# A change to a kernel

A Trainium2 kernel in Tile. Each change is traced through the code before it is run; then its result is given, and at the end why.

## The inputs

From the reference program:

~~~python
D_MODEL = 1024
BATCH = 1
SEQ = 2048
DEPTH = 1
CHUNK = 64
HEAD_DIM = 64
N_HEADS_SB = 4
N_HEADS_CH = 8
CONV_CH = 256
CONV_WIDTH = 3
N_PREV_CHUNKS = 8
BAND = (N_PREV_CHUNKS + 1) * CHUNK
REL_CLIP = 128
Q_BLOCK = 128
D_SB = N_HEADS_SB * HEAD_DIM
D_CH = N_HEADS_CH * HEAD_DIM
D_MIX = D_SB + D_CH + CONV_CH
D_IN = 3 * D_SB + 3 * D_CH + 3 * CONV_CH
N_OUT_GROUPS = D_MIX // HEAD_DIM
D_FF = ((8 * D_MODEL // 3 + 255) // 256) * 256
EPS = 1e-6
kernel_name = "hybrid_stickbreak_chunkattn_shortconv_block"
_drawn_inputs = setup_inputs
def setup_inputs(seed: int = 0) -> dict:
    key = jax.random.key(seed)
    ks = jax.random.split(key, 14)
    f32 = jnp.float32
    def gain(k, n):
        return 1.0 + 0.02 * jax.random.normal(k, (DEPTH, n), f32)
    return {
        "x": jax.random.normal(ks[0], (BATCH, SEQ, D_MODEL), f32),
        "attn_norm_w": gain(ks[1], D_MODEL),
        "w_in": jax.random.normal(ks[2], (DEPTH, D_MODEL, D_IN), f32) * D_MODEL ** -0.5,
        "q_norm_w": gain(ks[3], HEAD_DIM),
        "k_norm_w": gain(ks[4], HEAD_DIM),
        "rel_bias": 0.1 * jax.random.normal(ks[5], (DEPTH, N_HEADS_CH, 2 * REL_CLIP + 1), f32),
        "conv_w": jax.random.normal(ks[6], (DEPTH, CONV_WIDTH, CONV_CH), f32) * CONV_WIDTH ** -0.5,
        "out_norm_w": gain(ks[7], D_MIX),
        "w_out": jax.random.normal(ks[8], (DEPTH, D_MIX, D_MODEL), f32) * D_MIX ** -0.5,
        "ffn_norm_w": gain(ks[9], D_MODEL),
        "w_gate": jax.random.normal(ks[10], (DEPTH, D_MODEL, D_FF), f32) * D_MODEL ** -0.5,
        "w_up": jax.random.normal(ks[11], (DEPTH, D_MODEL, D_FF), f32) * D_MODEL ** -0.5,
        "w_down": jax.random.normal(ks[12], (DEPTH, D_FF, D_MODEL), f32) * D_FF ** -0.5,
    }
def setup_inputs(seed=0):
    import zlib
    import numpy as np
    out = dict(_drawn_inputs(seed))
    spreads = {}
    factors = {'q_norm_w': 4.525,
     'k_norm_w': 5.723,
     'out_norm_w': 3.726,
     'ffn_norm_w': 5.106,
     'rel_bias': 3.528}
    for name, (base, spread) in spreads.items():
        noise = np.random.default_rng([zlib.crc32(name.encode()), seed]).standard_normal(out[name].shape)
        drawn = base * np.exp(spread * noise) if base else spread * noise
        out[name] = __import__('jax').numpy.asarray(drawn.astype(out[name].dtype))
    for name, factor in factors.items():
        out[name] = (out[name] * factor).astype(out[name].dtype)
    return out
~~~

## The kernel

This version passes the check below. Parts that the changes do not touch are left out, as marked.

~~~python
from contextlib import ExitStack
from itertools import chain, islice
import concourse.bass as bass
import concourse.tile as tile
from concourse import mybir
from concourse._compat import with_exitstack
from concourse.masks import make_identity
F32 = mybir.dt.float32
F32R = mybir.dt.float32r
F16 = mybir.dt.float16
BF16 = mybir.dt.bfloat16
I32 = mybir.dt.int32
# ... lines 13 to 15 left out
D = 1024
KT = D // 128
HD = 64
# ... lines 19 to 23 left out
GRP = 512
CW = 640
def run_all(steps):
    for _ in steps:
        pass
def f32(ap):
    return ap.bitcast(F32)
@with_exitstack
def trunk(ctx: ExitStack, tc: tile.TileContext, x, anw, w_in, qnw, knw, biasx, conv_w, onw, w_out,
          fnw, w_gate, w_up, w_down, out):
    nc = tc.nc
    NTOK = x.shape[0]
    NB = NTOK // 128
    NG = NTOK // GRP
    DFF = w_gate.shape[1]
    NF = DFF // 128
    HALVES = [list(range(NG - 1, NG // 2 - 1, -1)), list(range(NG // 2 - 1, -1, -1))]
    HT = NTOK // 2
    MUL = nc.vector
    SH_T = ("k c", dict(k=KT))
    SH_N = ("k c", dict(k=4))
# ... lines 45 to 52 stand in the diff
    ident = consts.tile([128, 128], F32, name="ident")
    make_identity(nc, ident)
    ones = consts.tile([128, 128], BF16, name="ones")
    nc.vector.memset(ones, 1.0)
    identb = consts.tile([128, 128], BF16, name="identb")
    make_identity(nc, identb)
    never = consts.tile([128, 128], BF16, name="never")
    nc.vector.memset(never, 0.0)
    nc.gpsimd.affine_select(out=never, in_=never, pattern=[[1, 128]], compare_op=ALU.is_gt, fill=NEVER,
                            base=0, channel_multiplier=-1)
    zero = consts.tile([128, 1], F32, name="zero")
    nc.vector.memset(zero, 0.0)
    nw = consts.tile([128, 2], F32, name="nw")
    cw = consts.tile([128, 2, 3], F32, name="cw")
    qks = consts.tile([128, 3], F32, name="qks")
    halo = consts.tile([128, 2, 2], F32, name="halo")
    nc.vector.memset(halo, 0.0)
    ydr = [dp.tile([128, D], F32, name=f"ydr{t}") for t in range(NB)]
    x1d = [dp.tile([128, D], F32, name=f"x1d{t}") for t in range(NB)]
    ynd = [dp.tile([128, D], F32, name=f"ynd{t}") for t in range(NB)]
    class Bank:
        rings = {}
        def __init__(self):
            self.done = False
            self.piece = running[0]
            self.force = None
# ... lines 79 to 86 left out
    def bank(name, bufs, cols=512):
        ring = Bank.rings.setdefault(name, [])
        if len(ring) == bufs:
            old = ring.pop(0)
            while not old.done:
                old.force() if old.force is not None else advance(old.piece)
        ring.append(Bank())
        return ps.tile([128, cols], F32, name=name, tag=name, bufs=bufs), ring[-1]
    def acc():
        return bank("acc", 2)
    def sc1():
        return bank("sc", 3)
    def tpb():
        return bank("tp", 2)
    def advance(p):
        before, running[0] = running[0], p
        wait = next(p[1], "over")
# ... lines 104 to 111 left out
    def small(n, name, dt=F32):
        return sp.tile([128, n], dt, name=name, tag=f"{name}{n}", bufs=4)
# ... lines 114 to 116 left out
        nc.vector.tensor_scalar(y.bitcast(I32), a.bitcast(I32), 1, None, op0=ALU.logical_shift_right)
# ... lines 118 to 133 left out
    w_gate_k = w_gate.rearrange("(k p) c -> p k c", p=128)
    w_up_k = w_up.rearrange("(k p) c -> p k c", p=128)
    C_QA, C_KA, C_VA = 0, 256, 512
    C_QB, C_KB, C_VB = 768, 768 + 512, 768 + 1024
    C_GB = 768 + 1536
    def block(key):
        def cols(w, k, c, n):
            return [(lambda v: v, w[:, k, c:c + n])]
        every = slice(0, KT)
        if key[0] == "qk":
            c = 128 * key[1]
            return SH_T, False, "a", [cols(w_in_k, every, C_KA + c, 128), cols(w_in_k, every, C_QA + c, 128)]
        if key[0] == "cx":
            c = C_GB + 128 * key[1]
# ... lines 148 to 155 stand in the diff
        if key[0] == "o":
            return SH_N, True, "o", [cols(w_out_k, k, 256 * key[1], 256) for k in ks]
        return SH_QK, True, "a", [
            [((lambda v, s=s: v[:, :, s, :]), w_in_k[:, k, c + 128 * key[1]:c + 128 * key[1] + 128])
             for s, c in enumerate((C_QB, C_KB))] for k in ks]
    wd = {}
    DS = {}
    INV = {}
    def descale(key, i):
        ds, one = DS[key]
        return ds[:, 0:1] if one else ds[:, i:i + 1]
    class Weights:
        def __init__(self, plan):
            self.plan = plan
            self.raw, self.ready, self.steps = {}, {}, {}
            self.at = 0
            self.paced = True
        def load(self, n):
            if n >= len(self.plan) or n in self.raw or n in self.ready or self.plan[n] in wd:
                return
            shape, one, gain, srcs = block(self.plan[n])
            tiles = []
            for unit in srcs:
                raw = wp.tile([128, D], F32, name="wr", tag="wr", bufs=4)
# ... lines 180 to 184 left out
        def split(self, n):
            if n >= len(self.plan) or n in self.ready:
                return
            key = self.plan[n]
            if key in wd and n not in self.raw:
                made = []
                for t in wd[key]:
                    w = wp.tile([128, 2, D], F16, name="w16", tag="w16")
# ... lines 193 to 197 left out
            shape, one, gain, srcs = block(key)
            tiles = self.raw.pop(n)
# ... lines 200 to 214 left out
            sc = small(2, "wsc")
# ... lines 216 to 221 left out
            ds = consts.tile([128, 2], F32, name=f"ds{len(DS)}")
# ... lines 223 to 226 left out
            wd[key] = [dp.tile([128, 2, D], F16, name=f"wd{len(wd)}_{i}") for i in range(m)]
            for i, raw in enumerate(tiles):
                yield 1.5
                w = wp.tile([128, 2, D], F16, name="w16", tag="w16")
# ... lines 231 to 235 left out
        def start(self, n, after=0.0):
# ... lines 237 to 239 left out
            else:
                run_all(self.steps[n])
        def more(self, n):
            after = next(self.steps[n], None)
            if after is not None:
                later(after, lambda: self.more(n))
        def get(self, key):
            n = self.at
            assert self.plan[n] == key, (key, self.plan[n])
            self.at += 1
            if n not in self.steps:
                self.steps[n] = self.split(n)
            run_all(self.steps[n])
            self.load(n + 1)
            self.start(n + 1, 2.0)
            self.load(n + 2)
# ... lines 256 to 268 stand in the diff
            hp.tile([128, KT, GRP], F16, name=f"hl{g % len(HALVES[0])}")
# ... lines 270 to 276 stand in the diff
                nc.tensor.transpose(p[:, k * 128:(k + 1) * 128], xn[:, c:c + 128], ident)
            def parts(pk=p.rearrange("p (k c) -> p k c", k=4), ks=ks):
                nc.scalar.copy(hh[:, ks, cs], pk)
                nc.vector.tensor_tensor(hl[:, ks, cs], pk, hh[:, ks, cs], ALU.subtract)
            parts = bk.read(parts)
            yield 0.45
            parts()
    GS = {}
    def gain_row(key):
        w = {"a": anw, "o": onw, "f": fnw}[key]
        gt = xp.tile([128, D], F32, name="gain", tag="gain", bufs=1)
        nc.sync.dma_start(gt, bass.AP(tensor=w.tensor, offset=w.offset, ap=[[0, 128], [1, D]]))
        if key not in GS:
            gs = consts.tile([128, 2], F32, name=f"gs{key}")
            m = small(1, "gm")
            nc.vector.tensor_reduce(m, gt, axis=AX.X, op=ALU.max, apply_absolute_value=True)
# ... lines 293 to 299 stand in the diff
            INV[key] = gs[:, 1:2]
        nc.vector.tensor_scalar(gt, gt, GS[key][:, 0:1], None, op0=ALU.mult)
        return gt
    def junk():
        return xp.tile([128, D], BF16, name="junk", tag="junk", bufs=1)
    def rms_rows(tiles, gain):
        a = small(2, "sa")
        for i, xt in enumerate(tiles):
            nc.scalar.activation(junk(), xt, AF.Square, accum_out=a[:, i:i + 1])
        yield 0.0
        nc.vector.tensor_scalar(a, a, -0.5 / D, -0.5 * EPS, op0=ALU.mult, op1=ALU.add)
        r = rsqrt(a, 2, "rr")
        for i, xt in enumerate(tiles):
            nc.vector.scalar_tensor_tensor(xt, xt, r[:, i:i + 1], gain, op0=ALU.mult, op1=ALU.mult)
        yield 0.0
    def mm3(o, sh, sl, mh, ml, n, cost=0.65):
        for k in range(n):
            nc.tensor.matmul(o, sh(k), mh(k), start=(k == 0), stop=False)
            nc.tensor.matmul(o, sh(k), ml(k), start=False, stop=False)
            nc.tensor.matmul(o, sl(k), mh(k), start=False, stop=(k == n - 1))
            yield cost
# ... lines 321 to 326 left out
    def where(g):
        return (0, (g - NG // 2) * GRP) if g >= NG // 2 else (1, g * GRP)
# ... lines 329 to 352 left out
    class Rows:
        def __init__(self, H, groups, fetch, norm=None):
            self.H, self.fetch, self.norm = H, fetch, norm
            self.todo = [(g, t) for g in groups for t in (0, 2)]
            self.made = set()
            self.got = {}
            self.patient = False
        def get(self, g, t):
            if (g, t) not in self.got:
                self.got[g, t] = [self.fetch(g, b) for b in (t, t + 1)]
            return self.got[g, t]
        def ahead(self):
            if self.todo:
                g, t = self.todo.pop(0)
                if t == 0:
                    self.H[g] = hcols(g)
                tiles = self.get(g, t)
                if t == 0:
                    self.get(g, 2)
                if self.norm is not None:
                    yield from self.norm(tiles)
                for b, xt in zip((t, t + 1), tiles):
                    yield from to_T(xt, *self.H[g], b)
                del self.got[g, t]
                self.made.add((g, t))
        def need(self, g, t):
            while (g, t) not in self.made:
                yield from self.ahead()
        def beside(self, steps):
            more = iter(()) if self.patient else self.ahead()
            self.patient = False
            for i, c in enumerate(steps):
                yield c
                if i % 4 == 3:
                    yield from islice(more, 1)
            yield from more
    def normed(key):
        gain = []
        def norm(tiles):
            if not gain:
                gain.append(gain_row(key))
            yield from rms_rows(tiles, gain[0])
        return norm
    def x_rows(H, groups):
        def fetch(g, b):
            xt = xp.tile([128, D], F32, name="xt", tag="xt")
            r0 = g * GRP + b * 128
            nc.sync.dma_start(xt, x[r0:r0 + 128, :])
            return xt
        return Rows(H, groups, fetch, normed("a"))
    def y_rows(H, groups):
        def fetch(g, b):
            yt = xp.tile([128, D], F32, name="yt", tag="xt")
            nc.sync.dma_start(yt, ynd[g * 4 + b])
            return yt
        return Rows(H, groups, fetch)
# ... lines 409 to 413 left out
    def proj_T(H, groups, u, use, between=None):
        wh, wl = u
        for g in groups:
            hh, hl = H[g]
            if between is not None and g == groups[-1]:
                yield from between()
            o, bk = acc()
            yield from mm3(o, lambda k: wh[:, k, :], lambda k: wl[:, k, :], lambda k: hh[:, k, :],
                           lambda k: hl[:, k, :], KT)
            behind(bk.read(lambda g=g, o=o: use(g, o)))
    def proj_N(H, groups, units, use, prep=None):
        for g in groups:
            hh, hl = H.get(g, (None, None))
            for t in range(0, 4, 2):
# ... lines 428 to 434 stand in the diff
                        lambda k: units[k // 4][1][:, k % 4], KT, 0.33)
                    for s, cs in ((s, slice((t + s) * 128, (t + s + 1) * 128)) for s in range(2)))
                yield from prep.beside(steps) if prep is not None else steps
                behind(bk.read(lambda g=g, t=t, o=o: use(g, t, o)))
    def put_parts(src, pair, g, d, scale):
        half, c = where(g)
        st = ap.tile([128, 2, 520], F16, name="st", tag="w2")[:, :, :GRP]
        nc.scalar.activation(st[:, 0, :], src, AF.Copy, scale=scale)
        nc.vector.scalar_tensor_tensor(st[:, 1, :], src, scale, st[:, 0, :], op0=ALU.mult, op1=ALU.subtract)
        for part in range(2):
            nc.sync.dma_start(d[pair, half, part][:, c:c + GRP], st[:, part, :])
    def v_block(H, groups, W, c0, head0, prep=None):
        units = W.get(("v", c0))
        if head0 not in VS:
            vs = consts.tile([128, 1], F32, name=f"vs{head0}")
# ... lines 450 to 452 left out
        def use(g, t, o):
            st = ap.tile([128, 2, 4, 2, HD], F16, name="vst", tag="vst")
# ... lines 455 to 463 left out
    def stick_qk(H, groups, W, pair):
        key = ("qk", pair)
# ... lines 466 to 475 left out
    def chunk_qk(H, groups, W, pair):
        units = W.get(("cqk", pair))
# ... lines 478 to 507 left out
    def conv_block(H, groups, W, b, between=None):
        HC = {}
        GB = {}
# ... lines 511 to 520 left out
            t1 = ap.tile([128, 520], F32, name="t1", tag="w2")
# ... lines 522 to 529 left out
            nc.vector.scalar_tensor_tensor(t1[:, :512], o, descale(("cb", b), 0), t1[:, :512],
                                           op0=ALU.mult, op1=ALU.mult)
# ... lines 532 to 545 left out
    def turned(src, n):
        wh = ap.tile([128, CW], F16, name="wth", tag="wth")
        wl = ap.tile([128, CW], F16, name="wtl", tag="wtl")
        parts = [(0, 3), (3, 5)] if n == 5 else [(0, n)]
        tps = []
        for b0, b1 in parts:
            tps.append(tpb())
            for b in range(b0, b1):
                nc.tensor.transpose(tps[-1][0][:, (b - b0) * 128:(b - b0 + 1) * 128],
                                    src[:, b * 128:(b + 1) * 128], ident)
        yield
        for (tp, bk), (b0, b1) in zip(tps, parts):
            nc.scalar.activation(wh[:, b0 * 128:b1 * 128], tp[:, :(b1 - b0) * 128], AF.Copy, scale=WSC)
        yield
        for (tp, bk), (b0, b1) in zip(tps, parts):
            bk.done = True
            s = slice(b0 * 128, b1 * 128)
            nc.vector.scalar_tensor_tensor(wl[:, s], tp[:, :(b1 - b0) * 128], WSC, wh[:, s], op0=ALU.mult,
                                           op1=ALU.subtract)
        return wh, wl
# ... lines 566 to 576 left out
    def put_y(T, head, av, f):
        av, bk = av
        yield
        bk.done = True
        u = ap.tile([128, 2 * HD], F32, name="yu", tag="yu")
        nc.scalar.activation(u, av, AF.Copy, scale=f)
        yield
        nc.gpsimd.tensor_tensor(u[:, :HD], u[:, :HD], u[:, HD:], ALU.add)
        nc.sync.dma_start(ydr[T][:, head * HD:(head + 1) * HD], u[:, :HD])
    def scores(Q, cols, K, k0, n, diagonal=False):
        q1, q2 = Q
        z, bk = sc1()
        kc = K[:, k0:k0 + n]
        nc.tensor.matmul(z[:, :n], q1[:, cols], kc, start=True, stop=False)
        if diagonal:
            nc.tensor.matmul(z[:, :128], identb, never, start=False, stop=False)
# ... lines 593 to 599 stand in the diff
            N = n * 128
            def steps():
                z, bk = scores(Q, cols, K, (b - k0) * 128, N, b == T)
                yield
                bk.done = True
                be = ap.tile([128, CW], F32, name="be", tag="be")
                if b == T:
                    state["re"] = ap.tile([128, NB * 128 + 8], F32, name="re", tag="re")
                    nc.gpsimd.memset(state["re"][:, 0:1], 1.0)
                e = state["re"][:, (b - T) * 128:(b - T) * 128 + N + 1]
                re = e[:, 1:N + 1]
                nc.scalar.activation(re, z, AF.Sigmoid, scale=ZS[head // 2][:, 1:2])
                nc.scalar.activation(be[:, :N], z, AF.Sigmoid, scale=ZS[head // 2][:, 0:1])
# ... lines 613 to 621 left out
                av = state["av"]
# ... lines 623 to 631 left out
    def chunk_tile(T, head, K, k0, Q, V, cols, bias):
        n = min(5, NB - T)
        c0 = (T - k0) * 128
        def steps():
            s = ap.tile([128, CW], F32, name="s", tag="be")
            parts = [(0, 320), (320, 320)] if n == 5 else [(0, n * 128)]
# ... lines 638 to 662 left out
    def attend(half, groups, head):
        k0 = min(groups) * 4
        stick = head < 4
        more = 0 if half == 0 else (HT if stick else 512)
        K = ap.tile([128, HT + more], F16, name="k", tag="k")
        V = ap.tile([128, (HT + more) // 128, 2, HD], F16, name="v", tag="v")
        rows = slice(head % 2 * 64, head % 2 * 64 + 64)
# ... lines 670 to 683 left out
        for g in groups:
# ... lines 685 to 692 left out
            for t in range(3, -1, -1):
                T = g * 4 + t
                cols = slice(t * 128, (t + 1) * 128)
# ... lines 696 to 699 left out
    def y_fetch(T):
        yt = xp.tile([128, D], F32, name="yt", tag="xt")
        nc.sync.dma_start(yt, ydr[T])
        return yt
    def y_norm(T, yt, gain, tmp):
        a = small(16, "ya")
        for i in range(2):
            sq = tmp()[:, :512]
            nc.scalar.activation(sq, yt[:, i * 512:(i + 1) * 512], AF.Square)
            nc.vector.reduce_sum(a[:, 8 * i:8 * i + 8], sq.rearrange("p (n d) -> p n d", d=HD), axis=AX.X)
        nc.vector.tensor_scalar(a, a, -0.5 / HD, -0.5 * EPS, op0=ALU.mult, op1=ALU.add)
        r = rsqrt(a, 16, "yr")
        yv = yt.rearrange("p (n d) -> p n d", d=HD)
        nc.vector.tensor_tensor(yv, yv, r[:, :, None].to_broadcast([128, 16, HD]), ALU.mult)
        nc.gpsimd.tensor_tensor(yt, yt, gain, ALU.mult)
        nc.sync.dma_start(ynd[T], yt)
    def y_norms(half):
        assert traced[half] == 0, (half, traced)
        groups = HALVES[half]
        gain = gain_row("o")
        for i, g in enumerate(groups):
            for t in range(4):
                def start(T=g * 4 + t):
# ... lines 723 to 729 stand in the diff
                units = W.get(("o", cb))
                def use(g, t, o, cb=cb, cc=cc):
                    xs = xp.tile([128, 2, 256], F32, name="xs", tag="xs", bufs=2)
                    T = g * 4 + t
                    nc.sync.dma_start(xs, x[T * 128:T * 128 + 256, cc].rearrange("(b p) c -> p b c", p=128))
                    nc.vector.scalar_tensor_tensor(xs, o.rearrange("p (b c) -> p b c", b=2),
                                                   descale(("o", cb), 0), xs, op0=ALU.mult, op1=ALU.add)
# ... lines 737 to 763 stand in the diff
                rows[0].patient = True
            yield from v_block(H[half], groups, W, C_VA, 0, rows[half])
            if half == 0:
                late_consts()
            yield from stick_qk(H[half], groups, W, 0)
            later(8.0, lambda half=half: done.add((half, 0)))
            yield from stick_qk(H[half], groups, W, 1)
            later(8.0, lambda half=half: done.add((half, 1)))
            yield from conv_block(H[half], groups, W, 0)
            for p in range(4):
                if half == 1 and p == 0:
                    y_norms(0)
                if p % 2 == 0:
                    yield from v_block(H[half], groups, W, C_VB + 128 * p, 4 + 2 * p)
# ... lines 778 to 796 stand in the diff
        start = 3.6 * ng + 4 * unit
        whole = 3.6 * ng + 24 * unit
        src = fill()
        def run(upto):
            while clock[0] < upto:
                c = next(src, None)
                if c is None:
                    while waiting:
                        waiting.pop(0)[1]()
                    return False
                clock[0] += c
                while waiting and waiting[0][0] <= clock[0]:
                    waiting.pop(0)[1]()
            return True
        def count(half):
            bl = [NB - 4 * g - t for g in HALVES[half] for t in range(4)]
# ... lines 813 to 827 left out
        for half, groups in enumerate(HALVES):
            pieces, blocks = count(half)
# ... lines 830 to 833 left out
            for head in range(12):
                need = (half, head // 2 if head < 4 else 2 + (head - 4) // 2)
                while need not in done:
                    run(clock[0] + 0.5)
                for p in attend(half, groups, head):
                    if origin is None:
                        origin = clock[0]
                        step = (ends[half] - origin + BLK * blocks) / pieces
                    at += 1
                    spent += BLK * p[1]
                    stage(p[0], half, max(0.0, origin + at * step - spent - clock[0]))
        while line:
            beat(1.0)
        run(1e9)
        stream.paced = False
    with tc.tile_pool(name="ap", bufs=1) as ap0:
        class _Pool:
            BUFS = dict(k=2, q=4, be=5, re=2, w2=8, wth=3, wtl=3, v=2, vst=1, yu=2, bias=2)
            def tile(self, shape, dt, name, tag):
                return ap0.tile(shape, dt, name=name, tag=tag, bufs=self.BUFS[tag])
        ap = _Pool()
# ... lines 855 to 941 stand in the diff
    from concourse.bass_utils import run_bass_kernel_spmd as _run
    arrays = layout(inputs)
    nc = _bacc.Bacc("TRN2", target_bir_lowering=False, num_devices=1)
    args = [nc.dram_tensor(n, a.shape, mybir.dt.from_np(a.dtype), kind="ExternalInput").ap()
            for n, a in arrays.items()]
    shape = arrays["in_x"].shape
    args.append(nc.dram_tensor("out_0", shape, F32, kind="ExternalOutput").ap())
    with tile.TileContext(nc) as tc:
        trunk(tc, *args)
    r = _run(nc, [arrays], core_ids=[0])
# ... lines 952 to 964 left out
~~~

## The check

Each version is built for the chip and then run in the instruction-level simulator with its race detector on. The run must end, and the outputs must be finite and agree with the reference within bounds. A version can fail by a data race, a semaphore race, a deadlock, NaN or inf, wrong values, a read of memory that it has not written, or a refusal by the build. The simulator fills memory that was never written with NaN and refuses most reads of bytes that still belong to an earlier tile. Tile gives a tile its slot at its first write; tiles of one tag take their slots in the order in which the code first writes them, while other ready work may be reordered; a deadlock over slots is found when the kernel is built. The race detector takes semaphore waits and drains, with what follows from them, as order. Queue order serves between TensorE's matmuls and transposes, except in the row-tile case below; on another engine it does not order a compute instruction's write after an earlier compute instruction's read, whatever the distance. It also counts as data races, when nothing orders them, two engines on one PSUM bank and 32-partition quadrant, reads included; two matmuls from different row tiles of one tiling mode into one bank and quadrant; and two Pool instructions in which different Q7 cores both read or both write the same 16 partitions, the cores being counted from each operand's start partition. A wait on an engine's compute instruction covers its earlier compute instructions. Most reads of SBUF or PSUM bytes last written under another tensor's name are refused, padding included.

## Change 1, to the kernel above

~~~diff
--- before.py
+++ after.py
@@ -45,8 +45,8 @@
     SH_QK = ("k s c", dict(k=4, s=2))
     consts = ctx.enter_context(tc.tile_pool(name="consts", bufs=1))
     hp = ctx.enter_context(tc.tile_pool(name="hp", bufs=1))
-    wp = ctx.enter_context(tc.tile_pool(name="wp", bufs=8))
-    xp = ctx.enter_context(tc.tile_pool(name="xp", bufs=6))
+    wp = ctx.enter_context(tc.tile_pool(name="wp", bufs=4))
+    xp = ctx.enter_context(tc.tile_pool(name="xp", bufs=4))
     sp = ctx.enter_context(tc.tile_pool(name="sp", bufs=4))
     dp = ctx.enter_context(tc.tile_pool(name="dp", bufs=1, space=bass.MemoryType.DRAM))
     ps = ctx.enter_context(tc.tile_pool(name="ps", bufs=1, space=bass.MemoryType.PSUM))
@@ -148,8 +148,6 @@
             return SH_T, False, "a", [cols(w_in_k, every, c + 256, 128), cols(w_in_k, every, c + 512, 128)]
         if key[0] == "cb":
             return SH_T, False, "a", [cols(w_in_k, every, C_GB + 128 * key[1], 128)]
-        if key[0] == "gu":
-            return SH_T, False, "f", [cols(w, every, 128 * key[1], 128) for w in (w_gate_k, w_up_k)]
         ks = [slice(4 * i, 4 * i + 4) for i in range(2)]
         if key[0] == "v":
             return SH_N, True, "a", [cols(w_in_k, k, key[1], 256) for k in ks]
@@ -256,13 +254,13 @@
             shape = SH_T if block(key)[0] is SH_T else SH_N
             v = f"p ({shape[0]}) -> p {shape[0]}"
             return [tuple(w[:, j, :].rearrange(v, **shape[1]) for j in range(2)) for w in self.ready.pop(n)]
-    def load_down(f, low):
+    def load_down(f):
         raw = wp.tile([128, D], F32, name="wr", tag="wr", bufs=4)
         nc.sync.dma_start(raw, w_down[f * 128:(f + 1) * 128, :])
-        hi = wp.tile([128, D], F32R, name="wh", tag="w16")
+        hi = fp.tile([128, D], F32R, name="wh", tag="dw", bufs=4)
         nc.scalar.copy(hi, raw)
-        lo = wp.tile([128, D], F32R, name="wl", tag="w16")
-        low.tensor_tensor(lo, raw, f32(hi), ALU.subtract)
+        lo = fp.tile([128, D], F32R, name="wl", tag="dw", bufs=4)
+        nc.vector.tensor_tensor(lo, raw, f32(hi), ALU.subtract)
         return hi, lo
     def hcols(g):
         return hp.tile([128, KT, GRP], F16, name=f"hh{g % len(HALVES[0])}"), \
@@ -270,7 +268,7 @@
     def to_T(xn, hh, hl, t):
         cs = slice(t * 128, (t + 1) * 128)
         for i in range(2):
-            p, bk = sc1()
+            p, bk = sc1() if stream.paced else tpb()
             ks = slice(4 * i, 4 * i + 4)
             for k in range(4):
                 c = (4 * i + k) * 128
@@ -293,7 +291,7 @@
             nc.vector.tensor_scalar(m, m, 1e-30, None, op0=ALU.max)
             t = gs[:, 0:1].bitcast(I32)
             nc.vector.tensor_scalar(t, m.bitcast(I32), 23, None, op0=ALU.logical_shift_right)
-            nc.vector.tensor_scalar(t, t, -1.0, float(2 * 127 + 9), op0=ALU.mult, op1=ALU.add)
+            nc.vector.tensor_scalar(t, t, -1.0, float(2 * 127 + (7 if key == "f" else 9)), op0=ALU.mult, op1=ALU.add)
             nc.vector.tensor_scalar(t, t, 23, None, op0=ALU.logical_shift_left)
             nc.vector.reciprocal(gs[:, 1:2], gs[:, 0:1])
             GS[key] = gs
@@ -428,7 +426,7 @@
                 if prep is not None:
                     yield from prep.need(g, t)
                     hh, hl = H[g]
-                o, bk = acc()
+                o, bk = acc() if stream.paced else bank("av", 1)
                 steps = chain.from_iterable(
                     mm3(o[:, s * 256:(s + 1) * 256], lambda k, cs=cs: hh[:, k, cs],
                         lambda k, cs=cs: hl[:, k, cs], lambda k: units[k // 4][0][:, k % 4],
@@ -593,7 +591,8 @@
         nc.tensor.matmul(z[:, :n], q2[:, cols], kc, start=False, stop=True)
         return z[:, :n], bk
     def open_av():
-        return bank("av", 1, 2 * HD)
+        t, bk = bank("av", 1)
+        return t[:, :2 * HD], bk
     def stick_tile(T, head, K, k0, Q, V, cols):
         state = {}
         def piece(b, n):
@@ -723,7 +722,7 @@
                     yt = y_fetch(T)
                     later(5.0, lambda: y_norm(T, yt, gain, lambda: ap.tile([128, 520], F32, name="ysq", tag="w2")))
                 later(6.0 * (4 * i + t), start)
-    def out_proj(H, groups, W, prep, rows):
+    def out_proj(H, groups, W, prep):
         for g in groups:
             for cb in range(4):
                 cc = slice(cb * 256, (cb + 1) * 256)
@@ -737,27 +736,156 @@
                     for b in range(2):
                         nc.sync.dma_start(x1d[T + b][:, cc], xs[:, b, :])
                 yield from proj_N(H, [g], units, use, prep if cb == 0 else None)
-                if g == groups[-1] and cb in (1, 2) and len(groups) > 1:
-                    yield from rows.ahead()
-    def ffn_rows(H, groups):
-        def fetch(g, b):
-            xt = xp.tile([128, D], F32, name="xf", tag="xt")
-            last_row[where(g)[0]] = nc.sync.dma_start(xt, x1d[g * 4 + b])
-            return xt
-        return Rows(H, groups, fetch, normed("f"))
-    HF = [{}, {}]
-    last_row = [None, None]
-    frows = [ffn_rows(HF[i], groups) for i, groups in enumerate(HALVES)]
+    BS = {}
+    def operands(g, tmp, turn):
+        hh, hl = hcols(g)
+        i = g % len(HALVES[0])
+        bx = (hp if i else fp).tile([128, 3, 2, 4, 256], F16, name=f"bx{i}", tag=f"bx{i}", bufs=1)
+        hv, lv = (h.rearrange("p k c -> p (k c)").rearrange("p (o j k c) -> p o j k c", o=2, j=2, k=4)
+                  for h in (hh, hl))
+        B = [hv[:, 0], hv[:, 1], lv[:, 0], lv[:, 1], bx[:, 0], bx[:, 1], bx[:, 2]]
+        normf = normed("f")
+        tiles = {}
+        def fetch(t):
+            for b in (t, t + 2):
+                tiles[b] = xp.tile([128, D], F32, name="xf", tag="xt")
+                nc.sync.dma_start(tiles[b], x1d[g * 4 + b])
+        fetch(0)
+        yield 0.0
+        for t in range(2):
+            cs = slice(t * 128, (t + 1) * 128)
+            if t == 0:
+                fetch(1)
+            yield from normf([tiles[t], tiles[t + 2]])
+            def turned(xn, i):
+                p, bk = turn()
+                bk.done = True
+                for k in range(4):
+                    c = (4 * i + k) * 128
+                    nc.tensor.transpose(p[:, k * 128:(k + 1) * 128], xn[:, c:c + 128], ident)
+                f = tmp()
+                nc.scalar.copy(f, p)
+                return f
+            def parts(o, f):
+                fv = f.rearrange("p (k c) -> p k c", k=4)
+                nc.scalar.copy(B[o][:, 0, :, cs], fv)
+                nc.gpsimd.tensor_tensor(B[o][:, 1, :, cs], fv, B[o][:, 0, :, cs], ALU.subtract)
+            def less(a, b):
+                f = tmp()
+                nc.vector.tensor_tensor(f, a, b, ALU.subtract)
+                return f
+            b11 = turned(tiles[t], 0)
+            yield 0.45
+            parts(0, b11)
+            b12 = turned(tiles[t + 2], 0)
+            yield 0.45
+            t1 = less(b12, b11)
+            parts(2, t1)
+            b22 = turned(tiles[t + 2], 1)
+            yield 0.45
+            parts(6, b22)
+            t3 = less(b22, b12)
+            parts(4, t3)
+            t2 = less(b22, t1)
+            parts(1, t2)
+            b21 = turned(tiles[t], 1)
+            yield 0.45
+            parts(3, b21)
+            parts(5, less(b21, t2))
+        BS[g] = B
+    UD = {}
+    UW = {}
+    UR = {}
+    srcs_u = (w_gate_k, w_up_k)
+    def unit_load(p, i):
+        UR[p, i] = raws = []
+        for f in (2 * p, 2 * p + 1):
+            raw = wp.tile([128, D], F32, name="wr", tag="wr", bufs=4)
+            nc.sync.dma_start(raw.rearrange("p (k c) -> p k c", k=KT), srcs_u[i][:, :, 128 * f:128 * f + 128])
+            raws.append(raw)
+    def unit_norm(p, i):
+        ss = small(2, "ws", BF16)
+        for j, raw in enumerate(UR[p, i]):
+            with nc.allow_low_precision(reason="a bound, to a factor of two"):
+                nc.scalar.activation(junk(), raw, AF.Square, accum_out=ss[:, j:j + 1])
+        return ss
+    def unit_scale(p, i, ss):
+        o, bk = bank("av", 1) if not stream.paced else tpb()
+        bk.done = True
+        for j in range(2):
+            nc.tensor.matmul(o[:, 0:1], ones, ss[:, j:j + 1], start=j == 0, stop=j == 1)
+        t = small(1, "wt")
+        sc = consts.tile([128, 1], F32, name=f"us{p}_{i}")
+        ds = consts.tile([128, 1], F32, name=f"ud{p}_{i}")
+        nc.vector.tensor_scalar(t.bitcast(I32), o[:, 0:1].bitcast(I32), 24, None, op0=ALU.logical_shift_right)
+        nc.vector.tensor_scalar(t.bitcast(I32), t.bitcast(I32), -1.0, 203.0, op0=ALU.mult, op1=ALU.add)
+        nc.vector.tensor_scalar(sc.bitcast(I32), t.bitcast(I32), 23, None, op0=ALU.logical_shift_left)
+        nc.vector.reciprocal(ds, sc)
+        nc.vector.tensor_scalar(ds, ds, INV["f"], None, op0=ALU.mult)
+        UD[p, i] = sc, ds
+    def unit_tiles():
+        return (fp.tile([128, 4, 2, 512], F16, name="wa", tag="wa", bufs=2),
+                fp.tile([128, 3, 2, 512], F16, name="wb", tag="wb", bufs=2))
+    def unit_make(p, i):
+        r1, r2 = UR.pop((p, i))
+        sc = UD[p, i][0]
+        wa, wb = unit_tiles()
+        for r in (r1, r2):
+            nc.scalar.activation(r, r, AF.Copy, scale=sc)
+        a11, a12, a21, a22 = r1[:, :512], r1[:, 512:], r2[:, :512], r2[:, 512:]
+        def parts(dst, f):
+            nc.scalar.copy(dst[:, 0, :], f)
+            nc.gpsimd.tensor_tensor(dst[:, 1, :], f, dst[:, 0, :], ALU.subtract)
+        def made(op, a, b):
+            f = fp.tile([128, 512], F32, name="S", tag="S", bufs=4)
+            nc.vector.tensor_tensor(f, a, b, op)
+            return f
+        parts(wa[:, 0], a11)
+        s1 = made(ALU.add, a21, a22)
+        s2 = made(ALU.subtract, s1, a11)
+        parts(wa[:, 1], s2)
+        parts(wa[:, 2], s1)
+        parts(wa[:, 3], a12)
+        parts(wb[:, 0], made(ALU.subtract, a11, a21))
+        parts(wb[:, 1], a22)
+        parts(wb[:, 2], made(ALU.subtract, a12, s2))
+        UW[p, i] = wd["u", p, i] = [dp.tile([128, n, 2, 512], F16, name=f"u{p}_{i}{n}") for n in (4, 3)]
+        for w, t in zip((wa, wb), UW[p, i]):
+            nc.sync.dma_start(t, w)
+        return wa, wb
+    def unit_fetch(p, i):
+        wa, wb = unit_tiles()
+        for w, t in zip((wa, wb), UW[p, i]):
+            nc.sync.dma_start(w, t)
+        return wa, wb
     waiting = []
     clock = [0.0]
     done = set()
     def later(after, what):
         waiting.append((clock[0] + after, what))
         waiting.sort(key=lambda w: w[0])
+    def beside_of(steps, more, every=8):
+        for n, c in enumerate(steps):
+            yield c
+            if n % every == every - 1:
+                yield from islice(more, 1)
+        yield from more
+    def unit_first():
+        for u in ((0, 0), (0, 1)):
+            unit_load(*u)
+        yield 0.0
+        yield 0.0
+        ss = [unit_norm(*u) for u in ((0, 0), (0, 1))]
+        yield 0.0
+        yield 0.0
+        for u, v in zip(((0, 0), (0, 1)), ss):
+            unit_scale(*u, v)
     def fill():
         H = [{}, {}, {}]
         W = stream
         rows = [x_rows(H[0], HALVES[0]), x_rows(H[1], HALVES[1]), y_rows(H[2], HALVES[0])]
+        first = HALVES[0][0]
+        half_tile = lambda: ap.tile([128, 520], F32, name="bt", tag="w2")[:, :512]
         for half, groups in enumerate(HALVES):
             if half == 0:
                 yield from rows[0].ahead()
@@ -778,19 +906,13 @@
                 yield from chunk_qk(H[half], groups, W, p)
                 later(20.0, lambda p=p, half=half: done.add((half, 2 + p)))
             yield from conv_block(H[half], groups, W, 1, rows[half + 1].ahead)
-        yield from out_proj(H[2], HALVES[0], W, rows[2], frows[0])
+        yield from out_proj(H[2], HALVES[0][:1], W, rows[2])
+        yield from beside_of(out_proj(H[2], HALVES[0][1:], W, rows[2]), chain(
+            operands(first, half_tile, sc1), unit_first()))
     HALF = [("v", C_VA), ("qk", 0), ("qk", 1), ("cx", 0), ("cb", 0), ("v", C_VB), ("cqk", 0), ("cqk", 1),
             ("v", C_VB + 256), ("cqk", 2), ("cqk", 3), ("cx", 1), ("cb", 1)]
     OUT = [("o", cb) for cb in range(4)]
-    FFN = [("gu", f) for f in range(NF)]
-    stream = Weights(HALF * 2 + OUT * len(HALVES[0]) + FFN + OUT * len(HALVES[1]) + FFN)
-    def hidden(u, h):
-        (wh, wl), (hh, hl) = u, h
-        o, bk = acc()
-        bk.done = True
-        yield from mm3(o, lambda k: wh[:, k, :], lambda k: wl[:, k, :], lambda k: hh[:, k, :],
-                       lambda k: hl[:, k, :], KT)
-        return o
+    stream = Weights(HALF * 2 + OUT * NG)
     def weave():
         ng = len(HALVES[0])
         unit = 5.2 * ng
@@ -855,87 +977,190 @@
         with tc.manual_schedule(engines={mybir.EngineType.PE}):
             weave()
     fp = ctx.enter_context(tc.tile_pool(name="fp", bufs=1))
-    def ffn(half, groups):
-        X1 = {}
-        H = HF[half]
-        def product(u, g):
-            steps = hidden(u, H[g])
-            while True:
-                try:
-                    next(steps)
-                except StopIteration as e:
-                    return e.value
-        def silu(f, o):
-            sg = fp.tile([128, GRP], F32, name="sg", tag="sg", bufs=3)
-            nc.scalar.activation(sg, o, AF.Silu, scale=descale(("gu", f), 0))
-            return sg
-        def gated(f, sg, o):
-            nc.vector.scalar_tensor_tensor(sg, o, descale(("gu", f), 1), sg, op0=ALU.mult, op1=ALU.mult)
-            gh = fp.tile([128, GRP], F32R, name="gh", tag="gh", bufs=8)
-            gl = fp.tile([128, GRP], F32R, name="gl", tag="gl", bufs=8)
-            nc.scalar.copy(gh, sg)
-            nc.vector.tensor_tensor(gl, sg, f32(gh), ALU.subtract)
-            return gh, gl
-        def down(fs, G, W):
-            for g in groups:
-                for t in range(4):
-                    cs = slice(t * 128, (t + 1) * 128)
-                    for c in range(2):
-                        cc = slice(c * 512, (c + 1) * 512)
-                        o, bk = sc1()
-                        bk.done = True
-                        for i, f in enumerate(fs):
-                            gh, gl = G[f][g]
-                            wh, wl = W[f]
-                            st, en = i == 0, i == len(fs) - 1
-                            nc.tensor.matmul(o, gh[:, cs], wh[:, cc], start=st, stop=False)
-                            nc.tensor.matmul(o, gh[:, cs], wl[:, cc], start=False, stop=False)
-                            nc.tensor.matmul(o, gl[:, cs], wh[:, cc], start=False, stop=en)
-                        x1 = X1[g * 4 + t][:, cc]
-                        nc.vector.tensor_tensor(x1, o, x1, ALU.add)
-        sets = [list(range(i, min(i + 2, NF))) for i in range(0, NF, 2)]
-        prev = None
-        blocks = [g * 4 + t for g in HALVES[1] for t in range(4)]
-        ygain = []
-        for fs in sets:
-            G = {f: {} for f in fs}
-            if half == 0 and prev is not None and blocks:
-                T = blocks.pop(0)
-                if not ygain:
-                    ygain.append(gain_row("o"))
-                y_norm(T, y_fetch(T), ygain[0], lambda: fp.tile([128, GRP], F32, name="ysq", tag="sg", bufs=3))
-            if prev is None:
-                u, v = [stream.get(("gu", f)) for f in fs]
-                gate = {}
-                for g in groups:
-                    run_all(frows[half].need(g, 2))
-                    G[fs[0]][g] = gated(fs[0], silu(fs[0], product(u[0], g)), product(u[1], g))
-                    gate[g] = silu(fs[1], product(v[0], g))
-                for g in groups:
-                    G[fs[1]][g] = gated(fs[1], gate[g], product(v[1], g))
-                with tc.issue_after(last_row[half].ins):
-                    for g in groups:
-                        for t in range(4):
-                            x1 = fp.tile([128, D], F32, name="x1", tag="x1", bufs=8)
-                            nc.sync.dma_start(x1, x1d[g * 4 + t])
-                            X1[g * 4 + t] = x1
+    NP = NF // 2
+    order = [g for groups in HALVES for g in groups]
+    units = [(g, p, i) for g in order for p in range(NP) for i in range(2)]
+    def product(o, A, B):
+        for k in range(4):
+            ks = slice(k * 128, (k + 1) * 128)
+            ah, al = A[:, 0, ks], A[:, 1, ks]
+            bh, bl = B[:, 0, k, :], B[:, 1, k, :]
+            nc.tensor.matmul(o, ah, bh, start=k == 0, stop=False)
+            nc.tensor.matmul(o, ah, bl, start=False, stop=False)
+            nc.tensor.matmul(o, al, bh, start=False, stop=k == 3)
+    def q(name, bufs):
+        return fp.tile([128, 256], F32, name=name, tag=name, bufs=bufs)
+    SG = {}
+    G = {}
+    class Unit:
+        def __init__(self, g, p, i, w):
+            self.key = g, p, i
+            self.A = [w[0][:, o] for o in range(4)] + [w[1][:, o] for o in range(3)]
+        def got(self, f, t, c):
+            g, p, i = self.key
+            ds = UD[p, i][1]
+            if i == 0:
+                if (g, p) not in SG:
+                    SG[g, p] = [fp.tile([128, 512], F32, name="sg", tag="sg", bufs=2) for _ in range(2)]
+            sg = SG[g, p][f][:, t * 256:(t + 1) * 256]
+            if i == 0:
+                nc.scalar.activation(sg, c, AF.Silu, scale=ds)
             else:
-                for f in fs:
-                    u = stream.get(("gu", f))
-                    for g in groups:
-                        G[f][g] = gated(f, silu(f, product(u[0], g)), product(u[1], g))
-                down(prev[0], prev[1], {f: load_down(f, nc.vector) for f in prev[0]})
-            prev = (fs, G)
-        down(prev[0], prev[1], {f: load_down(f, nc.vector) for f in prev[0]})
-        for g in groups:
+                nc.vector.scalar_tensor_tensor(sg, sg, ds, c, op0=ALU.mult, op1=ALU.mult)
+        def mul(self, n, where):
+            o, bk = where()
+            bk.done = True
+            product(o[:, :256], self.A[n], BS[self.key[0]][n])
+            return o[:, :256]
+        def a1(self):
+            o = self.mul(0, acc)
+            self.s1 = q("s1", 2)
+            nc.scalar.copy(self.s1, o)
+        def a2(self):
+            o = self.mul(1, sc1)
+            self.u2 = q("u2", 1)
+            nc.vector.tensor_tensor(self.u2, o, self.s1, ALU.add)
+        def a3(self):
+            o = self.mul(4, sc1)
+            self.u3 = q("u3", 1)
+            nc.vector.tensor_tensor(self.u3, o, self.u2, ALU.add)
+        def a4(self):
+            self.c_of(self.mul(3, acc), self.s1, 0, 0)
+        def a5(self):
+            o = self.mul(2, sc1)
+            self.c_of(o, self.u3, 1, 1)
+            nc.vector.tensor_tensor(self.u2, o, self.u2, ALU.add)
+        def c_of(self, o, u, f, t):
+            c = q("c", 2)
+            nc.vector.tensor_tensor(c, o, u, ALU.add)
+            self.got(f, t, c)
+        def b1(self):
+            self.c_of(self.mul(5, sc1), self.u3, 1, 0)
+        def b2(self):
+            self.c_of(self.mul(6, sc1), self.u2, 0, 1)
+            g, p, i = self.key
+            if i == 1:
+                G[g, p] = []
+                for sg in SG.pop((g, p)):
+                    gh = fp.tile([128, GRP], F32R, name="gh", tag="gh", bufs=2)
+                    gl = fp.tile([128, GRP], F32R, name="gl", tag="gl", bufs=2)
+                    nc.scalar.copy(gh, sg)
+                    nc.vector.tensor_tensor(gl, sg, f32(gh), ALU.subtract)
+                    G[g, p].append((gh, gl))
+    X1 = {}
+    DW = {}
+    def x1_load(g):
+        X1[g] = []
+        for t in range(4):
+            x1 = fp.tile([128, D], F32, name="x1", tag="x1", bufs=4)
+            nc.sync.dma_start(x1, x1d[g * 4 + t])
+            X1[g].append(x1)
+    def down(g, p, ts):
+        for t in ts:
+            cs = slice(t * 128, (t + 1) * 128)
+            for c in range(2):
+                cc = slice(c * 512, (c + 1) * 512)
+                o, bk = tpb()
+                bk.done = True
+                for j, ((gh, gl), (wh, wl)) in enumerate(zip(G[g, p], DW[g, p])):
+                    nc.tensor.matmul(o, gh[:, cs], wh[:, cc], start=j == 0, stop=False)
+                    nc.tensor.matmul(o, gh[:, cs], wl[:, cc], start=False, stop=False)
+                    nc.tensor.matmul(o, gl[:, cs], wh[:, cc], start=False, stop=j == 1)
+                x1 = X1[g][t][:, cc]
+                nc.vector.tensor_tensor(x1, o, x1, ALU.add)
+    def s_tile():
+        return fp.tile([128, 512], F32, name="S", tag="S", bufs=4)
+    def y_side():
+        gain = gain_row("o")
+        for g in HALVES[1]:
             for t in range(4):
                 T = g * 4 + t
-                nc.sync.dma_start(out[T * 128:(T + 1) * 128, :], X1[T])
-    ffn(0, HALVES[0])
-    groups = HALVES[1]
-    H = {}
-    run_all(out_proj(H, groups, stream, y_rows(H, groups), frows[1]))
-    ffn(1, groups)
+                yt = y_fetch(T)
+                yield
+                yield
+                y_norm(T, yt, gain, lambda: fp.tile([128, 512], F32, name="ysq", tag="S", bufs=4))
+                yield
+    def proj_side(g):
+        H = {}
+        yield from out_proj(H, [g], stream, y_rows(H, [g]))
+    def operands_side(g):
+        yield from operands(g, s_tile, tpb)
+    second = HALVES[1]
+    sides = {}
+    for n, g in enumerate(order):
+        steps = []
+        if n == 0:
+            steps.append(y_side())
+        if n + 1 < len(order):
+            nxt = order[n + 1]
+            if nxt in second:
+                steps.append(proj_side(nxt))
+            steps.append(operands_side(nxt))
+        sides[g] = chain.from_iterable(steps)
+    def run_side(g, n):
+        for _ in islice(sides[g], n):
+            pass
+    def ffn():
+        run = {}
+        norms = {}
+        made = {}
+        made[units[0]] = unit_make(0, 0)
+        made[units[1]] = unit_make(0, 1)
+        for n in (2, 3):
+            if n < len(units):
+                unit_load(*units[n][1:])
+        x1_load(order[0])
+        last = None
+        n1 = 2 * NP
+        for n, u in enumerate(units):
+            g, p, i = u
+            new = n < n1 - 2
+            if new and units[n + 2] not in norms:
+                norms[n + 2] = unit_norm(*units[n + 2][1:])
+            if g not in BS:
+                run_all(sides[units[n - 1][0]])
+            U = Unit(g, p, i, made.pop(u))
+            U.a1()
+            if last is not None:
+                last.b1()
+                last.b2()
+            U.a2()
+            per = 3 if n >= n1 else 2
+            run_side(g, per)
+            U.a3()
+            run_side(g, per)
+            U.a4()
+            if new:
+                unit_scale(*units[n + 2][1:], norms.pop(n + 2))
+            if n + 2 < len(units):
+                nu = units[n + 2]
+                made[nu] = unit_make(*nu[1:]) if new else unit_fetch(*nu[1:])
+            if n + 4 < n1:
+                unit_load(*units[n + 4][1:])
+            prev = (g, p - 1) if p else (order[order.index(g) - 1], NP - 1)
+            if prev in G:
+                down(*prev, (0, 1) if i == 0 else (2, 3))
+            if i == 1:
+                if prev in G:
+                    del G[prev], DW[prev]
+                    if p == 0:
+                        for t in range(4):
+                            T = prev[0] * 4 + t
+                            nc.sync.dma_start(out[T * 128:(T + 1) * 128, :], X1[prev[0]][t])
+                        x1_load(g)
+                DW[g, p] = [load_down(f) for f in (2 * p, 2 * p + 1)]
+            U.a5()
+            run_side(g, per)
+            last = U
+        last.b1()
+        last.b2()
+        g = order[-1]
+        down(g, NP - 1, range(4))
+        for t in range(4):
+            T = g * 4 + t
+            nc.sync.dma_start(out[T * 128:(T + 1) * 128, :], X1[g][t])
+    with tc.manual_schedule(engines={mybir.EngineType.PE}):
+        ffn()
 def kernel(**inputs):
     import numpy as np
     import concourse.bacc as _bacc
~~~

### Trace

1. Hunks in order.
 - Pools: `wp` 8 to 4 slots, `xp` 6 to 4. "wr" keeps its own `bufs=4`.
 - `block`: "gu" removed.
 - `load_down`: raw in "wr", `wh`/`wl` now in `fp` tag "dw", 4 slots.
 - `to_T`, `proj_N`: PSUM rings "tp" and "av" once `stream.paced` is false. `open_av` gets a whole bank.
 - `gain_row`: 7 in place of 9 for "f".
 - New `operands` (`hh`, `hl`, `bx`), `unit_*` (tags "wr", "wa", "wb", "S"), `unit_first`.
 - `fill` and `stream` follow. `ffn` is replaced by seven-product units under manual PE order.

2. Algebra. Does the product set give the four blocks? A is `[a11, s2, s1, a12, a11-a21, a22, a12-s2]`; B is `[b11, t2, t1, b21, t3, b21-t2, b22]`.
 `a2` gives u2 = s2·t2 + a11·b11. `a3` adds (a11−a21)·t3. `a4` gives a11·b11 + a12·b21. `a5` gives u3 + s1·t1 for (1,1) and adds the same product to u2. `b1` adds a22·(b21−t2), `b2` adds (a12−s2)·b22.
 These are the Winograd identities, and (f, t) are (0,0), (1,1), (1,0), (0,1) as `got` receives them. Closed.

3. Scale. For weights of deviation 1/32, 256·1024 squares sum to about 2^8, exponent 135; shifted right by 24 this is 67; 203−67 = 136, so `sc` = 2^9 and weights have deviation 16. A gain near 5.5 has exponent 129; 261−129 = 132, factor 2^5. A normalised element is at most 32, so a value is below 32·256 = 8192, and a sum of four is below 32768, inside fp16. `INV["f"]` exists at the first `unit_scale`, since `chain(operands(...), unit_first())` runs operands first. Closed.

4. Buffers at the hand-over. `first` is 3, so `bx1` is in `hp`, and `fp`, opened only after the weave, is not needed there. Group 3's old `hh1`/`hl1` serve `HALVES[0][:1]`, whose projection is traced before; group 2 uses `hh0`/`hl0`. Closed.

5. Space in the last phase, in bytes per partition. `fp`: wa 16384, wb 12288, dw 16384, S 8192, sg 4096, gh and gl 8192, x1 16384, s1/u2/u3/c 6144, bx0 12288: 100352. `xp`: 16384+4096+2048+4096 = 26624. `wp`: 16384+16384 = 32768. `hp`: 32768+12288 = 45056. Sum 204800. With about 208 KiB usable (the Trainium skill's SBUF page), 8192 remain. Printed constants take 1280 for the four matrices, 160 for five small tiles, 1408 for 44 `us`/`ud`, about 544 for `ds`, 96 for `gs`, 96 for `vs`, at 32 bytes per small tile. The small tags have 4 slots of 32 or 64 bytes; some 15 of them are about 2 KiB. Near 6 KiB together, with some constants left out; no overflow is shown.

6. Engines. The Pool subtractions in `parts` read SBUF `f` and SBUF halves, since `turned` and `less` put results in SBUF. VectorE adds in `a2`, `a3`, `c_of` have one PSUM input. Legal.

7. "wr" ring by hand, NF = 22, NP = 11, n1 = 22. u0 = (p 0, i 0), u1 = (0,1), u2 = (1,0), and so on; each load takes two of four slots. Code order of first writes:
 - u0, u1 in `unit_first`; u2, u3 before the loop (`for n in (2, 3)`).
 - n=0: `unit_load(*units[n + 4][1:])` loads u4.
 - n=1: loads u5, then, as i is 1, `DW[g, p] = [load_down(f) for f in (2 * p, 2 * p + 1)]` asks for d0, two raw tiles.
 - n=2: u6.
 u2 and u3 fill the ring; u4 takes u2's slots, u5 takes u3's. When d0 is due, u4 and u5 hold all four. Tiles of one tag are first written in code order, so d0 cannot go before u4 or u5.

8. Who frees u4 or u5? Their readers are in `unit_make`: u4's at n=2 (`made[nu] = unit_make(...)`, n+2 = 4), u5's at n=3. In `unit_make` the read `parts(wa[:, 0], a11)` writes `wa`, tag "wa", two slots; `parts(wb[:, 1], a22)` writes `wb`, also two slots. So u4's raw pair is not released until u4's wa and wb have slots.

9. Who frees a wa slot for u4? u0 and u1 take the two; u2 replaces u0, u3 replaces u1. At n=2, u2 is the unit being multiplied and u3 is wanted at n=3. u2's wa is read by `a1`, `a2`, `a4` and `a5` (`self.mul(2, sc1)`, where A[2] is `w[0][:, 2]`). So u4's wa waits at least for the PE products of `a5` at n=2. Its wb waits for u2's `b2`, traced at n=3.

10. What stands before `a5` on the PE at n=2? Here p=1, i=0, `prev = (g, 0)`. `last.b2()` of u1 has run earlier in this trip and set `G[g, 0]`, so `if prev in G:` holds and `down(*prev, (0, 1) ...)` is traced before `U.a5()`. `ffn` runs under `tc.manual_schedule(engines={mybir.EngineType.PE})`, which keeps the PE in code order, so other work cannot lift `a5` above `down`.

11. What does `down` need? `DW[g, 0]`, whose `wh` is `nc.scalar.copy(hi, raw)` with raw = d0. The cycle is then:
 `down` matmuls at n=2 wait for `wh` from d0; d0 waits for u4's "wr" slots; u4's raw waits for `unit_make(u4)` to write wa; that waits for u2's wa; u2's wa waits for `a5` at n=2; `a5` waits behind `down` on the PE.

12. Could the ring have a spare slot? `load_down` and `unit_load` both name `bufs=4`, and the weave's "wr" users also have 4. Stream loads would only add holders. Could u5 still be unwritten, leaving room? It precedes d0 in the tag's order, and its slots come from u3, whose `unit_make` waits only for u1's `a5` at n=1 and `b2` early in n=2, both before `down`. So u5 does arrive. Could d0 take u5's slots? These are freed by `unit_make(u5)` at n=3, later still. No escape.

13. Is n=0 or n=1 stuck earlier? At n=0 `prev` is not a key of G (`order.index(g) - 1` is −1, group not reached), so no `down`. At n=1 the same. u2's make waits for u0's `a5` and `b2`, which nothing holds. The first blocked trip is n=2.

14. Other places. The "dw" tag has four slots for two pairs and is not the limit. "S" has four slots shared with `y_norm`; made tiles are consumed by copies and subtractions, except where wa or wb are awaited, which adds to the hold rather than easing it. PSUM rings are marked `done` at once in `mul` and `down`.

15. Weighing. Algebra, scale, operand engines and space close as far as printed. The slot cycle through "wr", "wa" and the fixed PE order holds on every schedule, and a deadlock over slots is found when the kernel is built, before any value is computed. Forecast: a deadlock at the third unit.

Verdict before the run: it deadlocks (chance of passing: 7 in 100).

### Result

The version deadlocked.

~~~text
DeadlockException: Deadlock detected!
Tile gain_18714 (needed by I-18715, InstDMACopy from kernel.py::286) is waiting for a slot of tag 'gain' (without tag= or offset=, a tile's tag is its name) of pool 'xp' (bufs=1); all of that tag's slots are held by gain_17736.
Tile x1_22713 (needed by I-22714, InstDMACopy from kernel.py::1056) is waiting for a slot of tag 'x1' (without tag= or offset=, a tile's tag is its name) of pool 'fp' (bufs=4); all of that tag's slots are held by x1_17693, x1_17695, x1_17697, x1_17699.
Tile w16_23243 (needed by I-23244, InstDMACopy from kernel.py::191) is waiting for a slot of tag 'w16' (without tag= or offset=, a tile's tag is its name) of pool 'wp' (bufs=4); all of that tag's slots are held by w16_17440, w16_17442, w16_22410, w16_22412.
Tile xs_23595 (needed by I-23596, InstDMACopy from kernel.py::733) is waiting for a slot of tag 'xs' (without tag= or offset=, a tile's tag is its name) of pool 'xp' (bufs=2); all of that tag's slots are held by xs_22941, xs_23238.
Tile wa_18262 (needed by I-18266, InstTensorCopy from kernel.py::837) is waiting for a slot of tag 'wa' (without tag= or offset=, a tile's tag is its name) of pool 'fp' (bufs=2); all of that tag's slots are held by wa_17812, wa_18026.
Tile wb_18263 (needed by I-18282, InstTensorCopy from kernel.py::837) is waiting for a slot of tag 'wb' (without tag= or offset=, a tile's tag is its name) of pool 'fp' (bufs=2); all of that tag's slots are held by wb_17813, wb_18027.
Tile wr_18060 (needed by I-18061, InstDMACopy from kernel.py::259) is waiting for a slot of tag 'wr' (without tag= or offset=, a tile's tag is its name) of pool 'wp' (bufs=4); all of that tag's slots are held by wr_17842, wr_17844, wr_18056, wr_18058.
Tile ysq_18346 (needed by I-18347, InstActivation from kernel.py::707) is waiting for a slot of tag 'S' of pool 'fp' (bufs=4); all of that tag's slots are held by S_18268, S_18270, S_18278, S_18284.
[cut]
~~~

## Trying a fix

Step 11 names the cycle. `wr_18060` is `load_down`'s raw tile, refused by u4's `wr_17842`, `wr_17844` and u5's `wr_18056`, `wr_18058`; `wa_18262` is u4's, held by `wa_17812`, `wa_18026`. The repair writes d0 before u5, whose load set the fault off.

~~~diff
--- before.py
+++ after.py
@@ -1136,6 +1136,4 @@
                 nu = units[n + 2]
                 made[nu] = unit_make(*nu[1:]) if new else unit_fetch(*nu[1:])
-            if n + 4 < n1:
-                unit_load(*units[n + 4][1:])
             prev = (g, p - 1) if p else (order[order.index(g) - 1], NP - 1)
             if prev in G:
@@ -1150,4 +1148,6 @@
                         x1_load(g)
                 DW[g, p] = [load_down(f) for f in (2 * p, 2 * p + 1)]
+            if n + 4 < n1:
+                unit_load(*units[n + 4][1:])
             U.a5()
             run_side(g, per)
~~~

The order becomes u4, d0, u5, u6, d1. d0 takes u3's slots, freed after u1's `b2` at n=2, ahead of `down`; its copies to "dw" free them for u5, in time for `unit_scale` at n=3. Later pairs repeat this, and no space is added. "S" also holds: only b11 stays live across `unit_make` in trips 4 and 5. Phases that the deadlock hid, notably `proj_side` through left-out helpers, remain the risk. Chance of passing: 66 in 100.

The patched version passed the check.

The run confirms the repair in the simulator, `proj_side` included; on a chip the patched version was not run. The patch cures the fault for the check: d0 is written before u5 and all seven products stay. It gives up some prefetch, since a later unit's "wr" pair now queues behind the down tiles. Both hunks are one move and were tested together.

## Why change 1 failed

The rule comes from the statement of Tile in the check: tiles of one tag are first written in code order, and, as the messages show, a tile waits while all its tag's slots are held. The prefetches written ahead of a tile must therefore leave it a slot, free or released by work that does not stand behind its reader on the PE. The patch still writes u4 ahead of d0, and u4 is released only after `down`, but d0 has u3's slots. Before the change, `ffn` ran outside `manual_schedule`, so the PE was not held to code order there: products that free prefetched tiles could go ahead of a waiting `down`.

On a chip. The build stops while the instructions are being ordered, so no program exists and nothing reaches a chip.

The trace in hindsight. The forecast was right, and by the reported cause. Steps 7 to 11 decided it, and their cycle holds. Step 8 leaves out `unit_norm`, a second reader of the raw pairs, which waits for neither wa nor wb and changes nothing in the cycle. Step 12 rightly excluded u5 as an escape, and step 13 rightly put the first blocked trip at n=2. Step 5's "some 15 of them" for small tags is a guess, with constants left out. The patched version keeps every tile size and slot count, which settles the space doubt, and its pass settles the algebra, scale and operand checks for the simulator.

To carry over. When one tag serves both prefetched tiles and tiles a fixed-order engine needs soon, list that tag's first writes in code order, and check that those ahead of the needed one leave it a slot, free or released by work that does not stand behind the needed tile's reader on that engine.
